# A change to a kernel

A Trainium2 kernel in Tile. Each change is traced through the code before it is run; then its result is given, and at the end why.

## The inputs

From the reference program:

~~~python
D_MODEL = 2048
BATCH = 1
SEQ = 256
DEPTH = 2
PLE_DIM = 256
NORM_EPS = 1e-6
ROPE_THETA = 10000.0
GDN_HEADS = 8
GDN_DK = 128
GDN_DV = 128
GDN_CONV = 4
GDN_CHUNK = 64
MLA_HEADS = 8
MLA_Q_RANK = 512
MLA_KV_RANK = 512
MLA_NOPE = 128
MLA_ROPE = 64
MLA_V = 128
MLA_BLOCK = 128
RET_HEADS = 8
RET_DK = D_MODEL // RET_HEADS
RET_DV = 2 * RET_DK
RET_CHUNK = 64
D_FF = 5632
FFN_CONV = 3
L0_SPLITS = (GDN_HEADS * GDN_DK, GDN_HEADS * GDN_DK, GDN_HEADS * GDN_DV, GDN_HEADS * GDN_DV,
             GDN_HEADS, GDN_HEADS, MLA_Q_RANK, MLA_KV_RANK, MLA_ROPE)
L0_IN = sum(L0_SPLITS)
L0_MIX = GDN_HEADS * GDN_DV + MLA_HEADS * MLA_V
L1_SPLITS = (RET_HEADS * RET_DK, RET_HEADS * RET_DK, RET_HEADS * RET_DV, RET_HEADS * RET_DV)
L1_IN = sum(L1_SPLITS)
L1_MIX = RET_HEADS * RET_DV
kernel_name = 'hybrid_gdn_mla_retnet_block'
~~~

The reference program's inputs, by name, type and shape:

~~~text
x: float32 [1, 256, 2048]
p: float32 [2, 1, 256, 256]
positions: int32 [1, 256]
l0_attn_norm: float32 [2048]
l0_w_in: float32 [2048, 5200]
l0_gdn_conv: float32 [4, 3072]
l0_gdn_A_log: float32 [8]
l0_gdn_dt_bias: float32 [8]
l0_gdn_norm: float32 [128]
l0_mla_q_norm: float32 [512]
l0_mla_w_uq: float32 [512, 1536]
l0_mla_kv_norm: float32 [512]
l0_mla_w_ukv: float32 [512, 2048]
l0_w_out: float32 [2048, 2048]
l0_ffn_norm: float32 [2048]
l0_ffn_w_up: float32 [2048, 11264]
l0_ffn_conv_w: float32 [3, 11264]
l0_ffn_conv_b: float32 [11264]
l0_ffn_w_down: float32 [5632, 2048]
l0_ple_proj: float32 [256, 2048]
l0_ple_gate_norm: float32 [2048]
l0_ple_gate: float32 [2048, 2048]
l1_attn_norm: float32 [2048]
l1_w_in: float32 [2048, 12288]
l1_ret_norm: float32 [4096]
l1_w_out: float32 [4096, 2048]
l1_ffn_norm: float32 [2048]
l1_ffn_w_up: float32 [2048, 11264]
l1_ffn_conv_w: float32 [3, 11264]
l1_ffn_conv_b: float32 [11264]
l1_ffn_w_down: float32 [5632, 2048]
l1_ple_proj: float32 [256, 2048]
l1_ple_gate_norm: float32 [2048]
l1_ple_gate: float32 [2048, 2048]
final_norm: float32 [2048]
~~~

## The kernel

This version passes the check below. Parts that the changes do not touch are left out, as marked.

~~~python
import math
from collections import deque
from functools import partial
from contextlib import ExitStack
from itertools import chain
import numpy as np
import concourse.bass as bass
import concourse.tile as tile
from concourse import mybir
from concourse._compat import with_exitstack
F32 = mybir.dt.float32
F32R = mybir.dt.float32r
I32 = mybir.dt.int32
AF = mybir.ActivationFunctionType
ALU = mybir.AluOpType
AX = mybir.AxisListType
PSUM = bass.MemoryType.PSUM
P = 128
T1B = 8
PIECE = 1024
GRAIN0 = 512
IDLE = (10, 4)
GRAIN = 1024
T2B = 27
XB = 18
RAWB = 4
WB = 4
PSA = 2
PSB = 4
UNIT = 3
LAG = 2
RET_SHARE = [(2, 7 / 6), (0, 1.0), (2, 1.0), (0, 1.0), (2, 1.0), (0, 1.0), (2, 1.0), (0, 0.25)]
RET_JOINT = 2
RATES = [1.7, 1.1, 1.1, 0.95, 2.8]
D = 2048
S = 256
NH = 2
KB = D // P
CG = 4
EPS = 1e-6
D_FF = 5632
NFT = D_FF // P
L0_IN = 5200
HEADS = 8
PLE = 256
NEG = -1e30
NORMS = ["l0_attn_norm", "l0_ffn_norm", "l0_ple_gate_norm", "l1_attn_norm", "l1_ffn_norm", "l1_ple_gate_norm"]
C_NORM = {n: 16 * i for i, n in enumerate(NORMS)}
C_QN = 96
C_KVN = 100
C_GN = 104
C_RN = 105
C_GC = 137
N_PAR0 = 233
N_FFN = 352
MATS = ["triu", "sl", "incl", "m8", "f8", "f16", "f32", "f64", "perm", "mc0", "mz", "mc"]
M_OFF = {n: P * i for i, n in enumerate(MATS)}
C_IRET = P * len(MATS)
C_IMLA = C_IRET + 1
C_SIGN = C_IRET + 2
C_TOP = C_IRET + 3
C_BOT = C_IRET + 4
N_CST = C_IRET + 5
def _pieces(value, bits, count):
    out = []
    rest = value
    for _ in range(count):
        if rest == 0.0:
            break
        e = math.floor(math.log2(abs(rest)))
        q = 2.0 ** (e - bits + 1)
        part = math.floor(rest / q) * q
        out.append(part)
        rest -= part
    return out
@with_exitstack
def trunk(ctx: ExitStack, tc: tile.TileContext, a: dict):
    nc = tc.nc
    out = a["out"]
    cp = ctx.enter_context(tc.tile_pool(name="cp", bufs=1))
    rawp = ctx.enter_context(tc.tile_pool(name="rawp", bufs=RAWB))
    wp = ctx.enter_context(tc.tile_pool(name="wp", bufs=WB))
    xp = ctx.enter_context(tc.tile_pool(name="xp", bufs=XB))
    tp = ctx.enter_context(tc.tile_pool(name="tp", bufs=T2B))
    sp = ctx.enter_context(tc.tile_pool(name="sp", bufs=12))
    psa = ctx.enter_context(tc.tile_pool(name="psa", bufs=PSA, space=PSUM))
    psb = ctx.enter_context(tc.tile_pool(name="psb", bufs=PSB, space=PSUM))
    V, A, G, T = nc.vector, nc.scalar, nc.gpsimd, nc.tensor
    cnt = [0]
    def nm(s):
        cnt[0] += 1
        return f"{s}_{cnt[0]}"
    def t2(shape=(P, 512), dt=F32):
        return tp.tile(list(shape), dt, tag="t2", name=nm("t2"))
    def t1(shape=(P, S), dt=F32):
        return tp.tile(list(shape), dt, tag="t1", name=nm("t1"), bufs=T1B)
    def small(n):
        return sp.tile([P, n], F32, tag="small", name=nm("small"))
    def pa():
        return psa.tile([P, 2, 512], F32, tag="pa", name=nm("pa"))
    def pb():
        return psb.tile([P, 512], F32, tag="pb", name=nm("pb"))
    def xtile():
        return xp.tile([P, 2, 2, S], F32R, tag="xg", name=nm("xg"))
    def v4(t):
        return t.rearrange("p (u d) -> p u d", u=4)
    def bcm(m, n):
        return m.unsqueeze(1).to_broadcast([P, n, m.shape[-1]])
    def bcs(s, n):
        return s.unsqueeze(2).to_broadcast([P, s.shape[-1], n])
    h = [[None] * CG for _ in range(NH)]
    def load_x(i, c, q=nc.sync):
        h[i][c] = t2()
        q.dma_start(h[i][c], a["x"][i * P : (i + 1) * P, c * 512 : (c + 1) * 512])
    slab = rawp.tile([P, 2048], F32, tag="raw", name="slab")
    cst = slab[:, :N_CST]
    iret = cp.tile([P, 1], F32, name="iret", tag="iret")
    par = cp.tile([P, N_PAR0], F32, name="par", tag="par")
    ident = cp.tile([P, P], F32, name="ident", tag="ident")
    nc.scalar.dma_start(ident, a["cst"][:, N_CST : N_CST + P])
    ones = cp.tile([P, P], F32, name="ones", tag="ones")
    G.memset(ones, 1.0)
    mhalf = cp.tile([P, 16], F32, name="mhalf", tag="mhalf")
    G.memset(mhalf, -0.5)
    M = {n: cst[:, o : o + P] for n, o in M_OFF.items()}
    def col(c):
        return par[:, c : c + 1]
    def rsqrt(dst, src, n):
        G.tensor_tensor(dst, src, mhalf[:, :n], op=ALU.pow)
# ... lines 130 to 133 left out
    def load(src, k, n, parts=1):
        raw = rawp.tile([P, k, n], F32, tag="raw", name=nm("raw"))
        rows = src.rearrange("(k p) n -> p k n", p=P)
        for q in range(0, k, k // parts):
            c = slice(q, q + k // parts)
            nc.sync.dma_start(raw[:, c], rows[:, c])
        return raw
    def split(src, k, n, views=None):
        raw = ahead.popleft() if ahead else load(src, k, n)
        return cut(raw, k, n, views)
    def cut(raw, k, n, views=None):
        his, los = [], []
        step = max(1, PIECE // n)
        for k0 in range(0, k, step):
            kp = min(step, k - k0)
            hi = wp.tile([P, kp, n], F32R, tag="hi", name=nm("hi"))
            lo = wp.tile([P, kp, n], F32R, tag="lo", name=nm("lo"))
# ... lines 151 to 159 left out
        return his, los
    def run(gen):
        try:
            while True:
                next(gen)
        except StopIteration as e:
            return e.value
    last_mm = [None]
    todo = deque()
    def behind(step):
        with tc.issue_after(last_mm[0].ins):
            return step()
    def later(*steps):
        todo.extend(steps)
    def stepwise(gen, n):
        def step():
            with tc.issue_after(last_cast[0].ins), tc.issue_after(last_diff[0].ins):
                next(gen, None)
        later(*[step] * n)
    def turn():
        if todo:
            behind(todo.popleft())
    def weave(main, filler, rate):
        owed = 0.0
        while True:
            owed += rate
            while owed >= 1.0:
                owed -= 1.0
                next(filler, None)
            if behind(lambda: next(main, main)) is main:
                break
        run(filler)
    def turns(*gens):
        gens = list(gens)
        while gens:
            for g in list(gens):
                try:
                    next(g)
                    yield
                except StopIteration:
                    gens.remove(g)
    def mm3(o, ops, first, last):
        for n, (l, r) in enumerate(ops):
            T.matmul(o, l[0], r[0], start=first and n == 0, stop=False)
            T.matmul(o, l[0], r[1], start=False, stop=False)
        for n, (l, r) in enumerate(ops):
            T.matmul(o, l[1], r[0], start=False, stop=last and n == len(ops) - 1)
    def xr(tiles, k):
        t = tiles[k // 2]
        return t[:, k % 2].rearrange("p s t -> p (s t)"), t[:, k % 2, 0]
    def xl(tiles, k, i):
        t = tiles[k // 2]
        return t[:, k % 2, 0, i * P : (i + 1) * P], t[:, k % 2, 1, i * P : (i + 1) * P]
    def gemm_b(w, c0, tiles):
        ps = pa()
        for c in range(2):
            hi, lo = split(w[c * 1024 : (c + 1) * 1024, c0 : c0 + 256], 8, 256)
            for j in range(2):
                for k in range(8):
                    x2, xh = xr(tiles, c * 8 + k)
                    wh = hi[k][:, j * P : (j + 1) * P]
                    first = c == 0 and k == 0
                    last_mm[0] = T.matmul(ps[:, j], wh, x2, start=first, stop=False)
                turn()
                yield
            for j in range(2):
                for k in range(8):
                    last_mm[0] = T.matmul(ps[:, j, :S], lo[k][:, j * P : (j + 1) * P], xr(tiles, c * 8 + k)[1], start=False, stop=c == 1 and k == 7)
            turn()
            yield
        return ps
    def joined(ps, r):
        u = t2((P, 2, S))
        A.copy(u, ps[:, :, S:])
        V.tensor_add(u, u, ps[:, :, :S])
        if r is not None:
            V.tensor_tensor(u, u, bcm(r, 2), op=ALU.mult)
        return u
    def gemm_a(w, r0, nkb, c0, n, tiles, ps=None, begin=True, end=True):
# ... lines 239 to 242 left out
        while k0 < nkb:
            nk = min(4, nkb - k0)
            hi, lo = split(w[r0 + k0 * P : r0 + (k0 + nk) * P, c0 : c0 + n], nk, n)
            for i in range(NH):
                for k in range(nk):
                    xh, xw = xl(tiles, k0 + k, i)
                    T.matmul(o[i], xh, hi[k], start=begin and k0 + k == 0, stop=False)
                    last_mm[0] = T.matmul(o[i], xw, hi[k], start=False, stop=False)
                turn()
                yield
            for i in range(NH):
                for k in range(nk):
                    last_mm[0] = T.matmul(o[i], xl(tiles, k0 + k, i)[0], lo[k], start=False, stop=end and k0 + k == nkb - 1)
            turn()
            yield
            k0 += nk
        return ps
    def gained(src, gain):
        tiles = []
        for k2 in range(2):
            t = xtile()
            ps = pb()
            for kk in range(2):
                k = k2 * 2 + kk
                for i in range(NH):
                    T.transpose(ps[:, kk * S + i * P : kk * S + (i + 1) * P], src[i][:, k * P : (k + 1) * P], ident)
            for kk in range(2):
                g = col(gain + k2 * 2 + kk)
                pk = ps[:, kk * S : (kk + 1) * S]
                A.activation(t[:, kk, 0], pk, AF.Copy, scale=g)
                V.scalar_tensor_tensor(t[:, kk, 1], pk, g, t[:, kk, 0].bitcast(F32), op0=ALU.mult, op1=ALU.subtract)
            tiles.append(t)
        return tiles
    def gained_apart(src, gain):
        tiles, whole = [], []
        for k2 in range(2):
            ps = pb()
            for kk in range(2):
                k = k2 * 2 + kk
                for i in range(NH):
                    T.transpose(ps[:, kk * S + i * P : kk * S + (i + 1) * P], src[i][:, k * P : (k + 1) * P], ident)
            y = t2((P, 2, S))
            for kk in range(2):
                A.activation(y[:, kk], ps[:, kk * S : (kk + 1) * S], AF.Copy, scale=col(gain + k2 * 2 + kk))
            tiles.append(xtile())
            put_split(tiles[-1], 0, 2, y)
            whole.append(y)
        return tiles, whole
    class Norm:
        def __init__(self, gain, forms=None, narrow=False):
            self.gain = gain
            self.forms = forms
            self.narrow = narrow
            self.tiles = []
            self.ssq = small(8)
            self.r = None
        def feed(self, c):
            src = [h[i][c] for i in range(NH)]
            if self.forms is not None and c < 2:
                tiles, whole = gained_apart(src, self.gain + c * 4)
                self.forms.add(*whole, narrow=self.narrow and c == 0)
            else:
                tiles = gained(src, self.gain + c * 4)
            self.tiles += tiles
            self.squares(c)
        def squares(self, c):
            for i in range(NH):
                A.activation(t2(), h[i][c], AF.Square, accum_out=self.ssq[:, i * 4 + c : i * 4 + c + 1])
        def finish(self):
            ms = small(2)
            V.tensor_reduce(ms, self.ssq.rearrange("p (i c) -> p i c", i=NH), axis=AX.X, op=ALU.add)
            V.tensor_scalar(ms, ms, 1.0 / D, EPS, op0=ALU.mult, op1=ALU.add)
            self.r = small(2)
            rsqrt(self.r, ms, 2)
        def diagonal(self):
            self.dg = t1((P, 2, P))
            V.tensor_tensor(self.dg, bcm(ident, 2), bcs(self.r, P), op=ALU.mult)
        def broadcast(self):
            ps = pb()
            T.matmul(ps[:, :S], ones, self.dg.rearrange("p a b -> p (a b)"), start=True, stop=True)
            self.bc = cp.tile([P, S], F32, name=nm("rbc"), tag="rbc")
            A.copy(self.bc, ps[:, :S])
        def close(self):
            later(self.finish, self.diagonal, self.broadcast)
    def proj_add(w, parts, cols, after=None):
        for c in cols:
            ps = pa()
            for n, (r0, tiles, nkb) in enumerate(parts):
                yield from gemm_a(w, r0, nkb, c * 512, 512, tiles, ps, n == 0, n == len(parts) - 1)
            for i in range(NH):
                V.tensor_add(h[i][c], h[i][c], ps[:, i])
            if after is not None:
                later(partial(after, c))
    class Forms:
        def __init__(self):
            self.hi = []
            self.lo = []
        def add(self, y0, y1, narrow=False):
            a11, a21, a12, a22 = y0[:, :, :P], y0[:, :, P:], y1[:, :, :P], y1[:, :, P:]
            f = [t2((P, 2, 2, P)) for _ in range(2)]
            s1, s2, s3, s4 = f[0][:, 0], f[0][:, 1], f[1][:, 0], f[1][:, 1]
            V.tensor_sub(s1, a22, a21)
            V.scalar_tensor_tensor(s2, s1, -1.0, a11, op0=ALU.mult, op1=ALU.subtract)
            V.tensor_sub(s3, a11, a21)
            V.scalar_tensor_tensor(s4, a12, -1.0, s2, op0=ALU.mult, op1=ALU.subtract)
            his, los = [], []
            for j in range(2):
                if narrow:
                    parts = [(f[j][:, n], t1((P, 2, P), F32R), t1((P, 2, P), F32R)) for n in range(2)]
                else:
                    parts = [(f[j], t2((P, 2, 2, P), F32R), t2((P, 2, 2, P), F32R))]
                for src, hi, lo in parts:
                    A.copy(hi, src)
                    V.tensor_sub(lo, src, hi.bitcast(F32))
                    his += [hi] if narrow else [hi[:, 0], hi[:, 1]]
                    los += [lo] if narrow else [lo[:, 0], lo[:, 1]]
            self.hi.append(his)
            self.lo.append(los)
        def left(self, n):
            def at(q, k):
                return self.hi[q][n][:, k], self.lo[q][n][:, k]
            return at
    class Quads:
        def __init__(self, w, r0, cols, total):
            self.blocks = [w[r0 : r0 + 8 * P, c0 : c0 + 512].rearrange("(q h k p) n -> q h p k n", q=2, h=2, k=2) for c0 in cols]
            self.total = total
        def put(self, dst, hh, e):
            for q in range(2):
                nc.sync.dma_start(dst[q], self.blocks[e][q, hh])
        def plus(self, hh, e):
            for q in range(2):
                G.dma_start(self.total[q], self.blocks[e][q, hh], accum_op=ALU.add)
        def begin(self):
            self.put(self.total, 0, 0)
        def fresh(self, hh, e):
            raw = rawp.tile([P, 4, 512], F32, tag="raw", name=nm("raw"))
            dst = [raw[:, 2 * q : 2 * q + 2] for q in range(2)]
            self.put(dst, hh, e)
            return dst
    class Sevens:
        def __init__(self, jobs):
            self.jobs = deque(jobs)
            self.total = [xtile().bitcast(F32).rearrange("p a b c -> p a (b c)") for _ in range(2)]
            self.following()
        def following(self):
            if self.jobs:
                self.quads = Quads(*self.jobs.popleft(), self.total)
                self.quads.begin()
    DRAIN = object()
    def beside(main, side, lag, share):
        n, owed = 0, 0.0
        while True:
            try:
                if next(main) is DRAIN:
                    run(side)
                    continue
            except StopIteration as e:
                return e.value
            n += 1
            if n % UNIT == 0 and n > lag * UNIT:
                owed += share
                while owed >= 1.0:
                    owed -= 1.0
                    for _ in range(UNIT):
                        next(side, None)
    def into_h(c):
        def put(i, e, src, minus=False):
            V.tensor_tensor(h[i][c + e], h[i][c + e], src, op=ALU.subtract if minus else ALU.add)
        return put
    def into_new(cells):
        def put(i, e, src, minus=False):
            if (i, e) in cells:
                V.tensor_tensor(cells[i, e], cells[i, e], src, op=ALU.subtract if minus else ALU.add)
            else:
                cells[i, e] = t2()
                A.activation(cells[i, e], src, AF.Copy, scale=-1.0 if minus else 1.0)
        return put
    def seven(sevens, tiles, forms, put):
        quads = sevens.quads
        run_t, fresh, plus = quads.total, quads.fresh, quads.plus
        def x(half, i):
            def at(q, k):
                return xl(tiles, 4 * q + 2 * half + k, i)
            return at
        def product(o, left, right, start):
            los = []
            for q in range(2):
                hi, lo = cut(right[q], 2, 512)
                los.append(lo)
                for k in range(2):
                    l = left(q, k)
                    T.matmul(o, l[0], hi[k], start=start and q + k == 0, stop=False, skip_group_check=True)
                    last_mm[0] = T.matmul(o, l[1], hi[k], start=False, stop=False, skip_group_check=True)
                turn()
                yield
            for q in range(2):
                for k in range(2):
                    last_mm[0] = T.matmul(o, left(q, k)[0], los[q][k], start=False, stop=q + k == 2, skip_group_check=True)
            turn()
            yield
        acc = pb()
        yield from product(acc, x(0, 0), run_t, True)
        put(0, 0, acc)
        plus(0, 1)
        one = pb()
        yield from product(one, x(1, 0), fresh(1, 0), True)
        put(0, 0, one)
        two = pb()
        yield from product(two, forms.left(0), run_t, True)
        put(1, 1, two, True)
        plus(1, 1)
        b22 = fresh(1, 1)
        yield from product(two, forms.left(3), b22, False)
        put(0, 1, two, True)
        t3 = fresh(0, 1)
        for q in range(2):
            V.tensor_add(t3[q], t3[q], b22[q])
        yield from product(acc, forms.left(1), run_t, False)
        put(0, 1, acc, True)
        plus(1, 0)
        yield from product(acc, forms.left(2), t3, False)
        put(1, 1, acc, True)
        yield from product(acc, x(1, 1), run_t, False)
        sevens.following()
        put(1, 0, acc)
    def put_split(t, k, n, src):
        A.copy(t[:, k : k + n, 0], src)
        V.tensor_sub(t[:, k : k + n, 1], src, t[:, k : k + n, 0].bitcast(F32))
    def rope_tables(inv, cos, sin, sign):
        return run(rope_steps(inv, cos, sin, sign))
    def rope_steps(inv, cos, sin, sign):
        big = 2.0 * math.pi * 4096.0
        magic = 1.5 * 2.0 ** 23
        ang = t1((P, S))
        m = t1((P, S))
        n = t1((P, S))
        def turns_of(dst, period):
            V.tensor_scalar(dst, ang, 1.0 / period, None, op0=ALU.mult)
            V.tensor_scalar(dst, dst, magic, None, op0=ALU.add)
            V.tensor_scalar(dst, dst, -magic, None, op0=ALU.add)
        def take(k, parts):
            for part in parts:
                V.scalar_tensor_tensor(ang, k, -part, ang, op0=ALU.mult, op1=ALU.add)
# ... lines 486 to 511 left out
    cos_t = cp.tile([P, S], F32, name="cos_t", tag="cos_t")
    sin_t = cp.tile([P, S], F32, name="sin_t", tag="sin_t")
    def idle(n):
        ps = pb()
        for _ in range(n):
            T.matmul(ps[:, :P], ones, ones, start=True, stop=True)
# ... lines 518 to 520 left out
    X = n0.tiles
# ... lines 522 to 550 left out
    def kept(o, n):
        return slab[:, N_CST + o : N_CST + o + n]
# ... lines 553 to 556 left out
    def r_copy(dst, src, i):
        A.activation(dst, src, AF.Copy, scale=n0.r[:, i : i + 1])
    posf = cp.tile([P, S], F32, name="posf", tag="posf")
    alog = cp.tile([P, HEADS], F32, name="alog", tag="alog")
    dtb = cp.tile([P, HEADS], F32, name="dtb", tag="dtb")
# ... lines 562 to 567 left out
        def hh(t):
            return t.rearrange("p h i -> p i h")
        def sm():
            return small(16).rearrange("p (i h) -> p i h", i=NH)
# ... lines 572 to 612 left out
    def low_rank(src):
        sq = small(2)
        for i in range(NH):
            A.activation(t2(), src[i], AF.Square, accum_out=sq[:, i : i + 1])
        V.tensor_scalar(sq, sq, 1.0 / 512, EPS, op0=ALU.mult, op1=ALU.add)
        rr = small(2)
        rsqrt(rr, sq, 2)
        for i in range(NH):
            V.tensor_scalar(src[i], src[i], rr[:, i : i + 1], None, op0=ALU.mult)
# ... lines 622 to 637 left out
        def taken(g3=g3, ps=ps):
            for i in range(NH):
                if g3 == 0:
                    r_copy(ab[:, i], ps[:, i, 0:16], i)
                    r_copy(cq[i][:, 0:352], ps[:, i, 16:368], i)
                elif g3 == 1:
                    r_copy(cq[i][:, 352:512], ps[:, i, 0:160], i)
                    r_copy(ckv[i][:, 0:208], ps[:, i, 160:368], i)
                else:
                    r_copy(ckv[i][:, 208:512], ps[:, i, 0:304], i)
                    r_copy(kr[:, i, 0:64], ps[:, i, 304:368], i)
                    r_copy(kr[:, i, 64:128], ps[:, i, 304:368], i)
# ... lines 650 to 653 left out
    def rope64(dst, src):
        ps = pb()
        T.matmul(ps[:, :S], M["perm"], src, start=True, stop=True)
        t = t1((P, S))
        V.tensor_mul(t, ps[:, :S], sin_t)
        V.tensor_mul(dst, src, cos_t)
        V.tensor_add(dst, dst, t)
    kp = [kept(0, S), cp.tile([P, S], F32, name="kp1", tag="kp1")]
    def make_kp():
        V.tensor_copy(iret, cst[:, C_IRET : C_IRET + 1])
        ps = pb()
        for i in range(NH):
            T.transpose(ps[:, i * P : (i + 1) * P], kr[:, i], ident)
        krT = t1((P, S))
        A.copy(krT, ps[:, :S])
        kro = t1((P, S))
        rope64(kro, krT)
        for j, c in ((0, C_TOP), (1, C_BOT)):
            V.tensor_scalar(kp[j], kro, cst[:, c : c + 1], None, op0=ALU.mult)
    triu_r = cp.tile([P, P], F32R, name="triu_r", tag="triu_r")
# ... lines 674 to 690 left out
    def units(f):
        ps = pb()
        for u in range(4):
            T.transpose(ps[:, u * P : (u + 1) * P], f[:, u // 2, (u % 2) * P : (u % 2 + 1) * P], ident)
        return ps
    def unT(t):
        ps = pb()
        for u in range(4):
            T.transpose(ps[:, u * P : (u + 1) * P], t[:, u], ident)
        return ps
    def mm4(l, r):
        ps = pb()
        for u in range(4):
            T.matmul(ps[:, u * P : (u + 1) * P], l[:, u], r[:, u], start=True, stop=True)
        return ps
    def mm2(l, r, fl=lambda j: j, fr=lambda j: j):
        ps = pb()
        for j in range(2):
            T.matmul(ps[:, j * P : (j + 1) * P], l[:, fl(j)], r[:, fr(j)], start=True, stop=True)
        return ps
    def first(j):
        return 2 * j
    def second(j):
        return 2 * j + 1
    def two(ps):
        return ps[:, : 2 * P].rearrange("p (j d) -> p j d", j=2)
    def unit_norm(f):
        ps = units(f)
        raw = t2((P, 4, P))
        A.copy(raw, v4(ps))
        sq = t2((P, 4, P))
        A.activation(sq, raw, AF.Square)
        ss = small(4)
        V.tensor_reduce(ss, sq, axis=AX.X, op=ALU.add)
        V.tensor_scalar(ss, ss, EPS, None, op0=ALU.add)
        rr = small(4)
        rsqrt(rr, ss, 4)
        return raw, rr
    class Pair:
        def __init__(self, hp):
            self.hp = hp
            self.us = slice(4 * hp, 4 * hp + 4)
        def sc(self, t):
            return t.rearrange("p h i -> p (h i)")[:, self.us]
        def masks(self):
# ... lines 736 to 745 left out
            E = self.E = t2((P, 4, P))
# ... lines 747 to 751 left out
        def solve(self):
# ... lines 753 to 788 left out
            for lev in (8, 16, 32, 64):
                F = t2((P, 4, P))
# ... lines 791 to 799 left out
                W = t2((P, 4, P))
# ... lines 801 to 876 left out
        def by_head(t, lo, hi):
            return t.rearrange("p k (j c) -> p k j c", j=2)[:, :, :, lo:hi]
# ... lines 879 to 882 left out
        hi, lo = split(a["l0_mla_w_uq"][:, 384 * hp : 384 * (hp + 1)], 4, 384, views)
        def high(o, ws, src):
            for k, w in enumerate(ws):
                T.matmul(o, w, xr(src, k)[0], start=k == 0, stop=False)
        def low(o, ws, src):
            for k, w in enumerate(ws):
                T.matmul(o[:, :S], w, xr(src, k)[1], start=False, stop=k == len(ws) - 1)
        def cols(t, j):
            return [t[k][:, j * P : (j + 1) * P] for k in range(4)]
# ... lines 892 to 904 left out
        hi, lo = split(a["l0_mla_w_ukv"][:, 512 * hp : 512 * (hp + 1)], 4, 512)
# ... lines 906 to 998 left out
    def ffn(l, nf, nxt, aside=None):
        pin = []
        w_up, w_dn = a[f"l{l}_ffn_w_up"], a[f"l{l}_ffn_w_down"]
        fp = cp.tile([P, N_FFN], F32, name=nm("fp"), tag="fp")
        nc.sync.dma_start(fp, a["par"][:, N_PAR0 + l * N_FFN : N_PAR0 + (l + 1) * N_FFN])
        Xf = nf.tiles
        def fc(c):
            return fp[:, c : c + 1]
        def conv(cb, j0):
            ps = yield from gemm_b(w_up, cb, Xf)
            u = joined(ps, nf.bc)
            y = t2((P, 2, S))
            for j in range(2):
                ct = j0 + j
                A.activation(y[:, j], u[:, j], AF.Identity, scale=fc(ct + 176), bias=fc(ct + 264))
                for lag in range(1, 3):
                    V.scalar_tensor_tensor(y[:, j, lag:], u[:, j, : S - lag], fc(ct + (2 - lag) * 88), y[:, j, lag:], op0=ALU.mult, op1=ALU.add)
            return y
        def up(g0, g1, tiles, forms):
            kept = []
            for jp in range(g0, g1, 2):
                tiles.append(xtile())
                yg = yield from conv(jp * P, jp)
                yu = yield from conv(D_FF + jp * P, NFT + jp)
                A.activation(yg, yg, AF.Silu)
                V.tensor_mul(yg, yg, yu)
                put_split(tiles[-1], 0, 2, yg)
                if forms is not None:
                    kept.append(yg)
                    if len(kept) == 2:
                        forms.add(*kept)
                        kept = []
        def plain(g0, g1, tiles, cols):
            for c in cols:
                ps = [pb() for _ in range(NH)]
                yield from gemm_a(w_dn, g0 * P, g1 - g0, c * 512, 512, tiles, ps)
                for i in range(NH):
                    V.tensor_add(h[i][c], h[i][c], ps[i])
        groups = [(g, min(g + 8, NFT)) for g in range(0, NFT, 8)]
        by_seven = {g0: [0, 2] if n < len(groups) - 2 else [0] for n, (g0, g1) in enumerate(groups[:-1])}
        sevens = []
        def down(g0, g1, tiles, forms):
            fast = chain(*[seven(sevens[0], tiles, forms, into_h(c)) for c in by_seven[g0]])
            rest = [c for c in range(CG) if c - c % 2 not in by_seven[g0]]
            slow = plain(g0, g1, tiles, rest)
# ... lines 1044 to 1053 left out
        for n, (g0, g1) in enumerate(groups):
            forms = Forms() if g1 < NFT else None
            cur = (g0, g1, [], forms)
            going = up(g0, g1, cur[2], forms)
            if prev is None:
                for _ in range(LAG * UNIT):
                    next(going)
                sevens.append(Sevens([(w_dn, g * P, (c * 512, c * 512 + 512)) for g, cols in by_seven.items() for c in cols]))
                run(going)
            else:
                side = down(*prev)
                share = sum(7 if c in by_seven[prev[0]] else 4 for c in range(0, CG, 2))
                beside(going, side, LAG, (share - (g1 == NFT)) / (2 * (g1 - g0) - LAG))
                run(side)
            if n == 1 and aside is not None:
                aside()
            if n == len(groups) - 2:
                pin.append(ple_input(l))
            prev = cur
        later(lambda: pin.append(ple_tiles(pin.pop())))
        run(proj_add(w_dn, [(prev[0] * P, prev[2], prev[1] - prev[0])], range(CG), nxt.feed))
        later(nxt.finish)
        return pin[0]
    def ple_input(l):
        pt = t2((P, NH, PLE))
        nc.scalar.dma_start(pt, a["p"][l].rearrange("(i p) d -> p i d", p=P))
        return pt
    def ple_tiles(pt):
        ps = pb()
        for k in range(2):
            for i in range(NH):
                T.transpose(ps[:, k * S + i * P : k * S + (i + 1) * P], pt[:, i, k * P : (k + 1) * P], ident)
        px = xtile()
        p3 = ps.rearrange("p (k t) -> p k t", k=2)
        put_split(px, 0, 2, p3)
        return px
    def ple_add(i, c, ps, psp, r):
        sg = t2()
        ins = A.activation(sg, ps, AF.Sigmoid, scale=r[:, i : i + 1])
        V.tensor_tensor(sg, psp, sg, op=ALU.mult)
        V.tensor_add(h[i][c], h[i][c], sg)
        return ins
    def ple(l, ng, nxt, px, pair, last=None):
        gate = a[f"l{l}_ple_gate"]
        cells = {}
        put = into_new(cells)
        side = seven(Sevens([(gate, 0, (pair * 512, pair * 512 + 512))]), ng.tiles[:4], ng.forms, put)
        def main():
            for c in range(CG - 1 if last is not None else CG):
                e = c - pair
                if e in (0, 1):
                    ps = yield from gemm_a(gate, 1024, 8, c * 512, 512, ng.tiles[4:])
                    for i in range(NH):
                        put(i, e, ps[:, i])
                else:
                    ps = yield from gemm_a(gate, 0, KB, c * 512, 512, ng.tiles)
                psp = [pb() for _ in range(NH)]
                yield from gemm_a(a[f"l{l}_ple_proj"], 0, 2, c * 512, 512, [px], psp)
                if e == 0:
                    yield DRAIN
                for i in range(NH):
                    ple_add(i, c, cells[i, e] if e in (0, 1) else ps[:, i], psp[i], ng.r)
                later(lambda: None, partial(nxt.feed, c))
        beside(main(), side, 4 if pair > 1 else 1, 1.0)
        if last is not None:
            last(CG - 1, ng, px)
        else:
            nxt.close()
    ng = Norm(C_NORM["l0_ple_gate_norm"], Forms(), True)
    cos_r = cp.tile([P, S], F32, name="cos_r", tag="cos_t")
    sin_r = cp.tile([P, S], F32, name="sin_r", tag="sin_t")
    px = ffn(0, n, ng, lambda: rope_tables(iret, cos_r, sin_r, None))
    n1 = Norm(C_NORM["l1_attn_norm"], Forms())
    ple(0, ng, n1, px, 2)
    def scaled_tables():
        V.tensor_mul(cos_r, cos_r, n1.bc)
        V.tensor_mul(sin_r, sin_r, n1.bc)
    later(scaled_tables)
    w1 = a["l1_w_in"]
    X1 = n1.tiles
    def ret_rope(c0):
        ps = yield from gemm_b(w1, c0, X1)
        u = joined(ps, None)
        t1 = t2((P, 2, S))
        V.tensor_tensor(t1, u, bcm(cos_r, 2), op=ALU.mult)
        V.tensor_tensor(u, u, bcm(sin_r, 2), op=ALU.mult)
        V.tensor_sub(t1[:, 0], t1[:, 0], u[:, 1])
        V.tensor_add(t1[:, 1], t1[:, 1], u[:, 0])
        return t1
    def ret_joint(i8, put):
        q = yield from ret_rope(256 * i8)
        if i8 == 0:
            start_sevens()
        k = yield from ret_rope(2048 + 256 * i8)
        dec = t2((P, 384))
        nc.scalar.dma_start(dec, a["decay"][:, 384 * i8 : 384 * (i8 + 1)])
        gv = gemm_a(w1, 1024, 8, 4096 + 512 * i8, 512, X1[4:])
        for _ in range(2):
            next(gv)
            yield
        ps = pb()
        for s, sl in ((0, slice(0, S)), (1, slice(S, 384))):
            for kk in range(2):
                T.matmul(ps[:, sl], k[:, kk, s * P : (s + 1) * P], q[:, kk, s * P :], start=kk == 0, stop=kk == 1)
        V.tensor_tensor(dec, ps[:, :384], dec, op=ALU.mult)
        pt = [t2((P, 384), F32R) for _ in range(2)]
        A.copy(pt[0], dec)
        V.tensor_sub(pt[1], dec, pt[0].bitcast(F32))
        for e in range(2):
            if e == 1:
                gv = gemm_a(w1, 1024, 8, 8192 + 512 * i8, 512, X1[4:])
            ps = yield from gv
            for i in range(NH):
                put(i, e, ps[:, i])
        return pt
    def ret_rest(i8, cells, pt):
        v, ys = [], []
        for i in range(NH):
            vh, vl = t2(dt=F32R), t2(dt=F32R)
            r = n1.r[:, i : i + 1]
            A.activation(vh, cells[i, 0], AF.Copy, scale=r)
            V.scalar_tensor_tensor(vl, cells[i, 0], r, vh.bitcast(F32), op0=ALU.mult, op1=ALU.subtract)
            v.append((vh, vl))
        def pl(c):
            return pt[0][:, c : c + P], pt[1][:, c : c + P]
        def attend():
            ps = [pb() for _ in range(NH)]
            mm3(ps[0], [(pl(0), v[0])], True, True)
            mm3(ps[1], [(pl(P), v[0]), (pl(S), v[1])], True, True)
            for i in range(NH):
                st = small(6)
                V.bn_stats(st, ps[i])
                mv = small(2)
                V.bn_aggr(mv, st)
                rs = small(2)
                V.tensor_scalar(rs[:, 0:1], mv[:, 1:2], EPS, None, op0=ALU.add)
                rsqrt(rs[:, 1:2], rs[:, 0:1], 1)
                y = t2()
                V.tensor_scalar(y, ps[i], mv[:, 0:1], rs[:, 1:2], op0=ALU.subtract, op1=ALU.mult)
                ys.append(y)
        def gate():
            for i in range(NH):
                t = cells[i, 1]
                A.activation(t, t, AF.Silu, scale=n1.r[:, i : i + 1])
                V.tensor_mul(ys[i], ys[i], t)
        return attend, lambda: None, gate, lambda: None, lambda: None, lambda: None, partial(ret_tiles, i8, ys)
    def ret_head(i8, tail):
        gq = ret_rope(256 * i8)
        later(lambda: None, *(tail[:1] if i8 % 2 else tail))
        q = yield from gq
        k = yield from ret_rope(2048 + 256 * i8)
        if i8 % 2:
            later(tail[1])
        dec = t2((P, 384))
        nc.scalar.dma_start(dec, a["decay"][:, 384 * i8 : 384 * (i8 + 1)])
        gv = gemm_a(w1, 0, KB, 4096 + 512 * i8, 512, X1)
        for _ in range(2):
            next(gv)
            yield
        ps = pb()
        for s, sl in ((0, slice(0, S)), (1, slice(S, 384))):
            for kk in range(2):
                T.matmul(ps[:, sl], k[:, kk, s * P : (s + 1) * P], q[:, kk, s * P :], start=kk == 0, stop=kk == 1)
        V.tensor_tensor(dec, ps[:, :384], dec, op=ALU.mult)
        pt = [t2((P, 384), F32R) for _ in range(2)]
        A.copy(pt[0], dec)
        V.tensor_sub(pt[1], dec, pt[0].bitcast(F32))
        ps = yield from gv
        v = []
        for i in range(NH):
            vh, vl = t2(dt=F32R), t2(dt=F32R)
            r = n1.r[:, i : i + 1]
            A.activation(vh, ps[:, i], AF.Copy, scale=r)
            V.scalar_tensor_tensor(vl, ps[:, i], r, vh.bitcast(F32), op0=ALU.mult, op1=ALU.subtract)
            v.append((vh, vl))
        gg = gemm_a(w1, 0, KB, 8192 + 512 * i8, 512, X1)
        for _ in range(2):
            next(gg)
            yield
        ps = [pb() for _ in range(NH)]
        def pl(c):
            return pt[0][:, c : c + P], pt[1][:, c : c + P]
        mm3(ps[0], [(pl(0), v[0])], True, True)
        mm3(ps[1], [(pl(P), v[0]), (pl(S), v[1])], True, True)
        ys = []
        for i in range(NH):
            st = small(6)
            V.bn_stats(st, ps[i])
            mv = small(2)
            V.bn_aggr(mv, st)
            rs = small(2)
            V.tensor_scalar(rs[:, 0:1], mv[:, 1:2], EPS, None, op0=ALU.add)
            rsqrt(rs[:, 1:2], rs[:, 0:1], 1)
            y = t2()
            V.tensor_scalar(y, ps[i], mv[:, 0:1], rs[:, 1:2], op0=ALU.subtract, op1=ALU.mult)
            ys.append(y)
        ps = yield from gg
        def gate():
            for i in range(NH):
                t = t2()
                A.activation(t, ps[:, i], AF.Silu, scale=n1.r[:, i : i + 1])
                V.tensor_mul(ys[i], ys[i], t)
        return gate, partial(ret_tiles, i8, ys)
    def ret_tiles(i8, ys):
        if i8 < 6:
            tiles, whole = gained_apart(ys, C_RN + 4 * i8)
            if i8 % 2 == 0:
                ret_f.append(Forms())
            ret_f[-1].add(*whole, narrow=i8 % 2 == 0)
        else:
            tiles = gained(ys, C_RN + 4 * i8)
        ret_x.extend(tiles)
    def ret_out(o, after=None):
        run(proj_add(a["l1_w_out"], [(1024 * o, ret_x[4 * o : 4 * o + 4], 8)], range(CG), after))
    nf1 = Norm(C_NORM["l1_ffn_norm"])
    ret_x = []
    ret_f = []
    sevens1 = []
    def start_sevens():
        jobs = [(w1, 0, (4096 + 512 * i, 8192 + 512 * i)) for i in range(RET_JOINT)]
        jobs += [(a["l1_w_out"], 1024 * o, (c, c + 512)) for o in range(3) for c in (0, 1024)]
        sevens1.append(Sevens(jobs))
    def ret_side(put):
        yield from seven(sevens1[0], X1[:4], n1.forms, put)
    def ret_sevens(o):
        for c in (0, 2):
            yield from seven(sevens1[0], ret_x[4 * o : 4 * o + 4], ret_f[o], into_h(c))
    tail = ()
    for i8 in range(HEADS):
        if i8 < RET_JOINT:
            cells = {}
            later(lambda: None, *tail)
            side = ret_side(into_new(cells))
            pt = beside(ret_joint(i8, into_new(cells)), side, *RET_SHARE[i8])
            run(side)
            tail = ret_rest(i8, cells, pt)
        else:
            if i8 in (2, 4, 6):
                side = ret_sevens(i8 // 2 - 1)
            tail = beside(ret_head(i8, tail), side, *RET_SHARE[i8])
    later(*tail)
    run(side)
    ret_out(3, nf1.feed)
    nf1.close()
    ng1 = Norm(C_NORM["l1_ple_gate_norm"], Forms(), True)
    px = ffn(1, nf1, ng1)
    nl = Norm(None)
    hf = {}
    before_last = small(2)
    def square(i, c):
        A.activation(t2(), h[i][c], AF.Square, accum_out=nl.ssq[:, i * 4 + c : i * 4 + c + 1])
    def weighted(c):
        fn = t2()
        nc.scalar.dma_start(fn, a["final_norm"][:, c * 512 : (c + 1) * 512].to_broadcast([P, 512]))
        return fn
    def scaled(c):
        fn = weighted(c)
        for i in range(NH):
            square(i, c)
            hf[i, c] = t2()
            V.tensor_mul(hf[i, c], h[i][c], fn)
        if c == CG - 2:
            V.tensor_reduce(before_last, nl.ssq.rearrange("p (i c) -> p i c", i=NH)[:, :, : CG - 1], axis=AX.X, op=ALU.add)
            V.tensor_scalar(before_last, before_last, 1.0 / D, EPS, op0=ALU.mult, op1=ALU.add)
    def store(q, i, c):
        q.dma_start(out[i * P : (i + 1) * P, c * 512 : (c + 1) * 512], hf[i, c])
    def halves(c, ng, px):
        fn = weighted(c)
        gate = a["l1_ple_gate"]
        psp = run(gemm_a(a["l1_ple_proj"], 0, 2, c * 512, 512, [px]))
        ps = [pb() for _ in range(NH)]
        parts = [split(gate[k0 * P : (k0 + 4) * P, c * 512 : (c + 1) * 512], 4, 512) for k0 in (0, 4)]
        every = slice(0, 512)
        def part(sp, k0, i, his, los, n=every):
            hi, lo = sp
            for k in range(4) if his else ():
                xh, xw = xl(ng.tiles, k0 + k, i)
                T.matmul(ps[i][:, n], xh, hi[k][:, n], start=k0 + k == 0, stop=False, skip_group_check=True)
                T.matmul(ps[i][:, n], xw, hi[k][:, n], start=False, stop=False, skip_group_check=True)
            for k in range(4) if los else ():
                T.matmul(ps[i][:, n], xl(ng.tiles, k0 + k, i)[0], lo[k][:, n], start=False, stop=k0 + k == KB - 1, skip_group_check=True)
        def total(i, n=every):
            sg = t2()
            first = A.activation(sg[:, n], ps[i][:, n], AF.Sigmoid, scale=ng.r[:, i : i + 1])
            V.tensor_tensor(sg[:, n], psp[:, i, n], sg[:, n], op=ALU.mult)
            last = V.tensor_add(h[i][c][:, n], h[i][c][:, n], sg[:, n])
            sq = small(1)
            A.activation(sg[:, n], h[i][c][:, n], AF.Square, accum_out=sq)
            return first, last, sq
        def plus_mean(base, sq):
            ms = small(1)
            V.tensor_scalar(ms, sq, 1.0 / D, base, op0=ALU.mult, op1=ALU.add)
            return ms
        def root(i, ms):
            rsqrt(ms, ms, 1)
            hf[i, c] = t2()
            return ms
        def by_vector(i, r, k):
            if k == c:
                V.scalar_tensor_tensor(hf[i, c], h[i][c], r, fn, op0=ALU.mult, op1=ALU.mult)
            else:
                V.tensor_scalar(hf[i, k], hf[i, k], r, None, op0=ALU.mult)
            store(nc.sync, i, k)
        def by_scalar(i, r, k):
            A.activation(hf[i, k], hf[i, k], AF.Copy, scale=r)
            store(nc.sync if (i, k) == (1, 0) else nc.scalar, i, k)
# ... lines 1360 to 1387 left out
    nl.feed = scaled
    ple(1, ng1, nl, px, 1, halves)
def _constants():
    i = np.arange(P)
    r, c = i[:, None], i[None, :]
    def block(b):
        return ((r // (2 * b) == c // (2 * b)) & (r // b % 2 == 1) & (c // b % 2 == 0))
# ... lines 1395 to 1429 left out
WEIGHTS = ["l0_w_in", "l0_mla_w_uq", "l0_mla_w_ukv", "l0_w_out", "l0_ffn_w_up", "l0_ffn_w_down", "l0_ple_proj",
           "l0_ple_gate", "l1_w_in", "l1_w_out", "l1_ffn_w_up", "l1_ffn_w_down", "l1_ple_proj", "l1_ple_gate"]
def _arrays(inputs):
    def arr(n):
        return np.asarray(inputs[n])
    def cols(v):
        return np.ascontiguousarray(v.reshape(-1, P).T)
    parts = [cols(arr(n)) for n in NORMS]
    parts += [cols(arr("l0_mla_q_norm")), cols(arr("l0_mla_kv_norm")), cols(arr("l0_gdn_norm")), cols(arr("l1_ret_norm"))]
    parts += [cols(arr("l0_gdn_conv"))]
    for l in range(2):
        parts += [cols(arr(f"l{l}_ffn_conv_w")), cols(arr(f"l{l}_ffn_conv_b"))]
    cst, dec = _constants()
    arrays = {
        "x": arr("x").reshape(S, D),
        "p": arr("p").reshape(2, S, PLE),
        "positions": arr("positions").reshape(1, S),
        "par": np.concatenate(parts, axis=1),
        "cst": cst,
        "decay": dec,
        "a_log": arr("l0_gdn_A_log").reshape(1, HEADS),
        "dt_bias": arr("l0_gdn_dt_bias").reshape(1, HEADS),
        "final_norm": arr("final_norm").reshape(1, D),
    }
    for n in WEIGHTS:
        arrays[n] = arr(n)
    return {n: np.ascontiguousarray(v) for n, v in arrays.items()}
def _build(arrays):
    import concourse.bacc as _bacc
    nc = _bacc.Bacc("TRN2", target_bir_lowering=False, num_devices=1)
    aps = {}
    feed = {}
    for n, v in arrays.items():
        feed[f"in_{n}_dram"] = v
        aps[n] = nc.dram_tensor(f"in_{n}_dram", v.shape, mybir.dt.from_np(v.dtype), kind="ExternalInput").ap()
    aps["out"] = nc.dram_tensor("out_0_dram", (S, D), F32, kind="ExternalOutput").ap()
    with tile.TileContext(nc) as tc:
        trunk(tc, aps)
    return nc, feed
def kernel(**inputs):
    from concourse.bass_utils import run_bass_kernel_spmd as _run
    nc, feed = _build(_arrays(inputs))
    r = _run(nc, [feed], core_ids=[0])
    return r.results[0]["out_0_dram"].reshape(1, S, D)
~~~

## The check

Each version is built for the chip and then run in the instruction-level simulator with its race detector on. The run must end, and the outputs must be finite and agree with the reference within bounds. A version can fail by a data race, a semaphore race, a deadlock, NaN or inf, wrong values, a read of memory that it has not written, or a refusal by the build. The simulator fills memory that was never written with NaN and refuses most reads of bytes that still belong to an earlier tile. Tile gives a tile its slot at its first write; tiles of one tag take their slots in the order in which the code first writes them, while other ready work may be reordered; a deadlock over slots is found when the kernel is built. The race detector takes semaphore waits and drains, with what follows from them, as order. Queue order serves between TensorE's matmuls and transposes, except in the row-tile case below; on another engine it does not order a compute instruction's write after an earlier compute instruction's read, whatever the distance. It also counts as data races, when nothing orders them, two engines on one PSUM bank and 32-partition quadrant, reads included; two matmuls from different row tiles of one tiling mode into one bank and quadrant; and two Pool instructions in which different Q7 cores both read or both write the same 16 partitions, the cores being counted from each operand's start partition. A wait on an engine's compute instruction covers its earlier compute instructions. Most reads of SBUF or PSUM bytes last written under another tensor's name are refused, padding included.

## Change 1, to the kernel above

~~~diff
--- before.py
+++ after.py
@@ -29,8 +29,8 @@
 PSB = 4
 UNIT = 3
 LAG = 2
-RET_SHARE = [(2, 7 / 6), (0, 1.0), (2, 1.0), (0, 1.0), (2, 1.0), (0, 1.0), (2, 1.0), (0, 0.25)]
-RET_JOINT = 2
+RET_SHARE = [(2, 7 / 6), (0, 1.0), (2, 1.5), (0, 1.0), (2, 1.5), (0, 1.0), (2, 1.0), (0, 0.25)]
+RET_JOINT = (0, 1, 3, 5)
 RATES = [1.7, 1.1, 1.1, 0.95, 2.8]
 D = 2048
 S = 256
@@ -289,7 +289,7 @@
             whole.append(y)
         return tiles, whole
     class Norm:
-        def __init__(self, gain, forms=None, narrow=False):
+        def __init__(self, gain, forms=None, narrow=None):
             self.gain = gain
             self.forms = forms
             self.narrow = narrow
@@ -300,7 +300,7 @@
             src = [h[i][c] for i in range(NH)]
             if self.forms is not None and c < 2:
                 tiles, whole = gained_apart(src, self.gain + c * 4)
-                self.forms.add(*whole, narrow=self.narrow and c == 0)
+                self.forms.add(*whole, narrow=c == self.narrow)
             else:
                 tiles = gained(src, self.gain + c * 4)
             self.tiles += tiles
@@ -389,8 +389,8 @@
                 self.quads = Quads(*self.jobs.popleft(), self.total)
                 self.quads.begin()
     DRAIN = object()
-    def beside(main, side, lag, share):
-        n, owed = 0, 0.0
+    def beside(main, side, lag, share, whole=False):
+        n, owed, given = 0, 0.0, 0
         while True:
             try:
                 if next(main) is DRAIN:
@@ -405,6 +405,9 @@
                     owed -= 1.0
                     for _ in range(UNIT):
                         next(side, None)
+                    given += 1
+                    if whole and given % 7 == 0:
+                        owed = 0.0
     def into_h(c):
         def put(i, e, src, minus=False):
             V.tensor_tensor(h[i][c + e], h[i][c + e], src, op=ALU.subtract if minus else ALU.add)
@@ -1114,16 +1117,16 @@
                 for i in range(NH):
                     ple_add(i, c, cells[i, e] if e in (0, 1) else ps[:, i], psp[i], ng.r)
                 later(lambda: None, partial(nxt.feed, c))
-        beside(main(), side, 4 if pair > 1 else 1, 1.0)
+        beside(main(), side, pair, 1.0)
         if last is not None:
             last(CG - 1, ng, px)
         else:
             nxt.close()
-    ng = Norm(C_NORM["l0_ple_gate_norm"], Forms(), True)
+    ng = Norm(C_NORM["l0_ple_gate_norm"], Forms(), 0)
     cos_r = cp.tile([P, S], F32, name="cos_r", tag="cos_t")
     sin_r = cp.tile([P, S], F32, name="sin_r", tag="sin_t")
     px = ffn(0, n, ng, lambda: rope_tables(iret, cos_r, sin_r, None))
-    n1 = Norm(C_NORM["l1_attn_norm"], Forms())
+    n1 = Norm(C_NORM["l1_attn_norm"], Forms(), 1)
     ple(0, ng, n1, px, 2)
     def scaled_tables():
         V.tensor_mul(cos_r, cos_r, n1.bc)
@@ -1259,7 +1262,7 @@
             tiles, whole = gained_apart(ys, C_RN + 4 * i8)
             if i8 % 2 == 0:
                 ret_f.append(Forms())
-            ret_f[-1].add(*whole, narrow=i8 % 2 == 0)
+            ret_f[-1].add(*whole)
         else:
             tiles = gained(ys, C_RN + 4 * i8)
         ret_x.extend(tiles)
@@ -1270,8 +1273,12 @@
     ret_f = []
     sevens1 = []
     def start_sevens():
-        jobs = [(w1, 0, (4096 + 512 * i, 8192 + 512 * i)) for i in range(RET_JOINT)]
-        jobs += [(a["l1_w_out"], 1024 * o, (c, c + 512)) for o in range(3) for c in (0, 1024)]
+        jobs = []
+        for i in range(HEADS):
+            if i in RET_JOINT:
+                jobs.append((w1, 0, (4096 + 512 * i, 8192 + 512 * i)))
+            if i in (2, 4, 6):
+                jobs += [(a["l1_w_out"], 512 * (i - 2), (c, c + 512)) for c in (0, 1024)]
         sevens1.append(Sevens(jobs))
     def ret_side(put):
         yield from seven(sevens1[0], X1[:4], n1.forms, put)
@@ -1280,22 +1287,24 @@
             yield from seven(sevens1[0], ret_x[4 * o : 4 * o + 4], ret_f[o], into_h(c))
     tail = ()
     for i8 in range(HEADS):
-        if i8 < RET_JOINT:
+        if i8 in RET_JOINT:
             cells = {}
+            side = ret_side(into_new(cells))
             later(lambda: None, *tail)
-            side = ret_side(into_new(cells))
             pt = beside(ret_joint(i8, into_new(cells)), side, *RET_SHARE[i8])
             run(side)
             tail = ret_rest(i8, cells, pt)
         else:
             if i8 in (2, 4, 6):
                 side = ret_sevens(i8 // 2 - 1)
-            tail = beside(ret_head(i8, tail), side, *RET_SHARE[i8])
+            tail = beside(ret_head(i8, tail), side, *RET_SHARE[i8], whole=True)
+            if i8 in (2, 4):
+                run(side)
     later(*tail)
     run(side)
     ret_out(3, nf1.feed)
     nf1.close()
-    ng1 = Norm(C_NORM["l1_ple_gate_norm"], Forms(), True)
+    ng1 = Norm(C_NORM["l1_ple_gate_norm"], Forms(), 0)
     px = ffn(1, nf1, ng1)
     nl = Norm(None)
     hf = {}
~~~

### Trace

1. The hunks, in order.
- Constants: `RET_SHARE` for heads 2 and 4 becomes 1.5; `RET_JOINT` becomes `(0, 1, 3, 5)`. `T1B = 8`, `T2B = 27`, `PSA` and `PSB` keep their values.
- `Norm.__init__` and `Norm.feed`: `narrow` is now the index of the c whose forms go to tag "t1"; the others go to "t2".
- `beside`: a counter `given`; with `whole`, `owed` is zeroed after every 7 units.
- `ple`: lag is `pair` (2 for layer 0, was 4; 1 for layer 1, as before).
- `ng`, `ng1`: narrow index 0. `n1`: narrow index 1 (was all in t2).
- `ret_tiles`: forms all in t2.
- `start_sevens`: jobs interleaved by head, weight rows `512 * (i - 2)`.
- Head loop: membership test, `side` made before `later`, `whole=True`, and `run(side)` after heads 2 and 4.

2. Does the job queue match the consumers? Jobs: joint 0, joint 1, out rows 0 (c 0, 1024), joint 3, out rows 1024 (twice), joint 5, out rows 2048 (twice). Consumers: `ret_side` at 0 and 1, `ret_sevens(0)` at 2, `ret_side` at 3, `ret_sevens(1)` at 4, `ret_side` at 5, `ret_sevens(2)` at 6. The orders match. `following()` runs on the `next` after a seven's 21st yield, and `run(side)` after heads 2 and 4 supplies that `next`, so `sevens.quads` is the joint job when head 3 or 5 first reads it. Building `side` before `later` changes nothing, since a generator body starts at its first `next`.

3. The units of head 2. The main generator yields 6 + 6 + 12 + 12 = 36 times. Lag 2 with UNIT 3 starts at n = 9. With 1.5 the running total given is 1, 3, 4, 6, 7 at n = 21, where `owed` is zeroed; then 8, 10, 11, 13, 14 at n = 36. That is 42 nexts, two sevens of 21 yields, and `run(side)` executes the last put.

4. Are `ret_x` and `ret_f` filled when `ret_sevens` slices them? Head 4 receives the 7-entry tail of joint head 3; with the leading lambda that is 8 todo entries, popped at main turns 1 to 8. `ret_tiles(3)` runs at turn 8 and the side first runs at n = 9, when `ret_x` has 8 entries and `ret_f[1]` both halves. Head 6 repeats this with 12 entries. Head 3 takes `(gate, ret_tiles(2))` as turns 2 and 3. Head 7 still gets a 2-tuple from head 6, so `tail[1]` is valid. These indices hold.

5. PSUM for the moved heads. In head 3 the previous gate still reads its `pa` tile; q takes the other slot and k needs the first back, after the gate at turn 2, which precedes k in the code. For `pb`, head 4's attend holds two before its side starts. Beside `ret_head`, the side needs at most two at once, `acc` with `one` or `two`, plus two attend outputs: four of four, with releases that do not need a fifth. No cycle here.

6. t1 in `ple(0, ng, n1, px, 2)`. `ng.forms` narrow at c 0 takes 8 t1 tiles: in `Forms.add`, j in 0..1, n in 0..1, each with `t1((P, 2, P), F32R), t1((P, 2, P), F32R)`. Now `n1.feed(1)` also wants 8. Are the first 8 read by then? Each c of main yields 12 + 3 = 15; the side's seven units come at n = 9, 12, ..., 27. `feed(1)` is queued only after c = 1 ends at n = 30. All reads of `ng.forms` in the seven precede it in the code, so the first 8 can be released. The shorter lag serves this.

7. Who else takes t1 after `n1.feed(1)`? `ple` ends with `nxt.close()`, that is `later(self.finish, self.diagonal, self.broadcast)`. `diagonal` does `self.dg = t1((P, 2, P))` and writes it with `V.tensor_tensor(self.dg, ...)`. That is a ninth tile of tag "t1", while `bufs=T1B` gives 8 slots. Can one of the eight from `n1.forms` be free at that point?

8. The readers of those eight. `forms.left(n)` returns `self.hi[q][n][:, k], self.lo[q][n][:, k]`; q = 1 is the list added at c = 1, the narrow one. `seven` uses `left(0)`, `left(3)`, `left(1)` and `left(2)`, and `product` reads both `l[0]` and `l[1]` of each. So all 4 hi and 4 lo tiles are still to be read. The sevens that use `n1.forms` are `ret_side` at heads 0, 1, 3 and 5; the last reads, hence the releases, now come in head 5. Even head 0's would be too late, as the next step shows.

9. Does anything before those reads need `dg`? Head 0's turns: lambda, `feed(3)`, `finish`, `diagonal`, `broadcast`, `scaled_tables` at turns 1 to 6; the side starts at n = 9. `broadcast` does `ps = pb()` and `T.matmul(ps[:, :S], ones, self.dg...)`, the first write of that pb tile. The sevens open with `acc = pb()`, and their form products write `two` and `acc`, pb tiles that the code first writes after it. Tiles of one tag are first written in code order, so none can be written before the broadcast matmul. That matmul waits for `dg`; `dg` waits for a t1 slot; each t1 slot waits for form products that write those later pb tiles. The cycle is closed. A second path runs through `n1.bc`, `scaled_tables` and `ret_rope`, which the main work of head 0 needs.

10. Could the old layout have hidden this? Before, `n1` had `narrow=False`, so its forms sat in t2 and t1 was empty of long-lived tiles at `diagonal`. `ng` and `ng1` never call `close` (`ffn` queues only `nxt.finish`), so their 8 narrow tiles meet no `dg`. No hunk touches `diagonal` or `T1B`, and no unseen line lies between `n1`'s creation and head 0 except those inside `ffn` and `gemm_a`, which run for other norms or return before a ninth t1 could be freed; the eight are pinned by printed readers.

11. t2 pressure also moves: four t2 tiles of `n1.forms` (c 0) live until head 5, and `ret_f` takes 8 per pair of heads, beside 8 for `h`, from 27. With `ret_f[1]` (8), `n1.forms` (4) and `h` (8) the standing total is 20 during head 4, leaving 7 for working tiles. That is tight, but it comes after the cycle found above and is of the same kind.

12. Weighing. Job order, indices, side counts and PSUM slots close. The t1 cycle does not depend on the schedule: nine t1 tiles on eight slots, the ninth needed before any of the eight can be released. It should surface as a slot deadlock when the kernel is built, before any value is computed. The forecast is a deadlock.

Verdict before the run: it deadlocks (chance of passing: 4 in 100).

### Result

The version deadlocked.

~~~text
DeadlockException: Deadlock detected!
Tile t1_2214_12412 (needed by I-12413, InstTensorTensor from kernel.py::319) is waiting for a slot of tag 't1' of pool 'tp' (bufs=8); all of that tag's slots are held by t1_2148_12106, t1_2149_12107, t1_2150_12108, t1_2151_12109, t1_2152_12114, t1_2153_12115, t1_2154_12116, t1_2155_12117.
Tile hi_2249_12603 (needed by I-12605, InstTensorCopy from kernel.py::156) is waiting for a slot of tag 'hi' of pool 'wp' (bufs=4); all of that tag's slots are held by hi_2228_12500, hi_2230_12508, hi_2240_12570, hi_2242_12578.
Tile raw_2280_12768 (needed by I-12769, InstDMACopy from kernel.py::371) is waiting for a slot of tag 'raw' of pool 'rawp' (bufs=4); all of that tag's slots are held by raw_2248_12601, raw_2261_12667, raw_2267_12705, raw_2274_12732.
If the tiles on a line above must be live at the same time, raise bufs= for their tag or give some of them another tag.
  line 1480, in kernel: nc, feed = _build(_arrays(inputs))
  line 1475, in _build: with tile.TileContext(nc) as tc:
~~~

## Trying a fix

Steps 7 to 9 found it: t1_2214_12412 is dg, the ninth t1 tile; t1_2148_12106 to t1_2155_12117 are n1's narrow forms. The hi and raw lines follow. The diagonal needs storage outside t1; rbc, which broadcast fills next, has its size and costs no space.

~~~diff
--- before.py
+++ after.py
@@ -316,10 +316,9 @@
             rsqrt(self.r, ms, 2)
         def diagonal(self):
-            self.dg = t1((P, 2, P))
-            V.tensor_tensor(self.dg, bcm(ident, 2), bcs(self.r, P), op=ALU.mult)
+            self.bc = cp.tile([P, S], F32, name=nm("rbc"), tag="rbc")
+            V.tensor_tensor(self.bc.rearrange("p (a b) -> p a b", a=2), bcm(ident, 2), bcs(self.r, P), op=ALU.mult)
         def broadcast(self):
             ps = pb()
-            T.matmul(ps[:, :S], ones, self.dg.rearrange("p a b -> p (a b)"), start=True, stop=True)
-            self.bc = cp.tile([P, S], F32, name=nm("rbc"), tag="rbc")
+            T.matmul(ps[:, :S], ones, self.bc, start=True, stop=True)
             A.copy(self.bc, ps[:, :S])
         def close(self):
~~~

The diagonal takes no t1 slot, so the forms may stay until head 5. The matmul reads rbc before the copy overwrites it, and Tile orders both. An unseen user of dg would break this. Tag t2 is tight in heads 2 and 4: 20 standing tiles, dec gone, pt and v make 26 of 27, so it should still fit. Chance of passing: 84 in 100.

The patched version passed the check.

The run confirms that the build completes, with the race detector and outputs passing; nothing was run on a chip. The patch cures the fault and keeps each part of the change. It adds one wait: the diagonal now waits for the last readers of the previous `rbc`, where before only the copy in `broadcast` did. The forecast's unseen users did no harm. Since `diagonal` is shared, no other printed place needs mending.

## Why change 1 failed

The deciding rule is that a tag's slot comes free only after the last access to the tile in it, here the last read. Tile applies it when the kernel is built, with `bufs=T1B` equal to 8.

`diagonal` also stands in the passing kernel. There `n1 = Norm(C_NORM["l1_attn_norm"], Forms())` kept its forms in "t2", so "t1" had room at that point. `ng` uses "t1", but its forms are read before `n1` reaches `diagonal`.

On a chip. The build stops while the instructions are being ordered, so no program exists and nothing reaches a chip.

The trace in hindsight. The forecast was right. Steps 7 to 9 decided it: a ninth "t1" tile at turn 4, against readers in a side that first runs at n = 9 and first reads the forms in its third unit.

Step 6 says "Each c of main yields 12 + 3 = 15". That holds for c = 0 and 1. At c = 2 and 3 `gemm_a` runs over 8 blocks, giving 6 + 3 = 9, plus `DRAIN` at c = 2. The count n = 30 stands.

Step 10 says "except those inside `ffn` and `gemm_a`". `ffn(0, ...)` runs before `n1` is made, and the left-out lines of `cut` do lie between.

Step 11's doubt about "t2" is settled: the patched version keeps that load and builds. Its pass also bears out the job order and PSUM counts of steps 2 to 5.

To carry over. When a change moves long-lived tiles into another tag, look at each other tile of that tag whose first write falls before their last read, including short-lived helpers such as `dg`. Where such a tile finds all `bufs` slots held by tiles still to be read, it only waits, unless the release of every one of those slots depends on it, directly or indirectly, for example through the first-write order of another tag. Then the build deadlocks.
